# A change to a kernel

A Trainium2 kernel in raw Bass. Each change is traced through the code before it is run; then its result is given, and at the end why.

## The inputs

From the reference program:

~~~python
D_MODEL = 1024
BATCH = 1
SEQ = 2048
DEPTH = 1
DEC_BATCH = 8
DEC_SEQ = 1
PAST_LEN = 2048
PAGE_SIZE = 128
HEAD_DIM = 64
N_HEADS = 8
D_ATT = N_HEADS * HEAD_DIM
D_CONV = D_MODEL - D_ATT
D_MIX = D_ATT + D_CONV
DILATED_CFGS = ((128, 1), (512, 4), (2048, 16))
WIN_MAX = max(w for w, _ in DILATED_CFGS)
ATT_BLK = 128
CONV_W = 31
NUM_BUCKETS = 32
MAX_DISTANCE = WIN_MAX
N_GROUPS = 4
EXPERTS_PER_GROUP = 8
N_EXPERTS = N_GROUPS * EXPERTS_PER_GROUP
TOP_K = 2
D_EXPERT = 512
EXPERT_BLK = 128
EPS = 1e-6
NEG_INF = -1e30
D_IN = 3 * D_ATT + 2 * D_CONV
kernel_name = 'hybrid_dilated_attn_conformer_conv_hmoe_step'
_drawn_inputs = setup_inputs
def setup_inputs(seed: int = 0) -> dict:
    key = jax.random.key(seed)
    ks = jax.random.split(key, 26)
    nrm = lambda k, s, sc: jax.random.normal(k, s, jnp.float32) * sc
    D = D_MODEL
    return {
        'x_prompt': nrm(ks[0], (BATCH, SEQ, D), 1.0),
        'x_sample': nrm(ks[1], (DEC_BATCH, DEC_SEQ, D), 1.0),
        'cache_k': nrm(ks[2], (DEPTH, DEC_BATCH, WIN_MAX, N_HEADS, HEAD_DIM), 1.0),
        'cache_v': nrm(ks[3], (DEPTH, DEC_BATCH, WIN_MAX, N_HEADS, HEAD_DIM), 1.0),
        'state_conv': nrm(ks[4], (DEPTH, DEC_BATCH, CONV_W - 1, D_CONV), 0.5),
        'c_prompt': nrm(ks[5], (BATCH, D), 1.0),
        'c_sample': nrm(ks[6], (DEC_BATCH, D), 1.0),
        'rel_bias': nrm(ks[7], (NUM_BUCKETS, N_HEADS), 0.1),
        'w_ada': nrm(ks[8], (DEPTH, D, 6 * D), 0.5 * D ** -0.5),
        'b_ada': nrm(ks[9], (DEPTH, 6 * D), 0.01),
        'g_norm1': 1.0 + nrm(ks[10], (DEPTH, D), 0.01),
        'w_in': nrm(ks[11], (DEPTH, D, D_IN), D ** -0.5),
        'conv_w': nrm(ks[12], (DEPTH, CONV_W, D_CONV), CONV_W ** -0.5),
        'conv_b': nrm(ks[13], (DEPTH, D_CONV), 0.01),
        'ln_g': 1.0 + nrm(ks[14], (DEPTH, D_CONV), 0.01),
        'ln_b': nrm(ks[15], (DEPTH, D_CONV), 0.01),
        'w_out': nrm(ks[16], (DEPTH, D_MIX, D), D_MIX ** -0.5),
        'g_norm2': 1.0 + nrm(ks[17], (DEPTH, D), 0.01),
        'w_router_group': nrm(ks[18], (DEPTH, D, N_GROUPS), D ** -0.5),
        'b_router_group': nrm(ks[19], (DEPTH, N_GROUPS), 0.01),
        'w_router_expert': nrm(ks[20], (DEPTH, D, N_EXPERTS), D ** -0.5),
        'b_router_expert': nrm(ks[21], (DEPTH, N_EXPERTS), 0.01),
        'w_expert_gate': nrm(ks[22], (DEPTH, N_EXPERTS, D, D_EXPERT), D ** -0.5),
        'w_expert_up': nrm(ks[23], (DEPTH, N_EXPERTS, D, D_EXPERT), D ** -0.5),
        'w_expert_down': nrm(ks[24], (DEPTH, N_EXPERTS, D_EXPERT, D), D_EXPERT ** -0.5),
        'g_final': 1.0 + nrm(ks[25], (D,), 0.01),
    }
def setup_inputs(seed=0):
    import zlib
    import numpy as np
    out = dict(_drawn_inputs(seed))
    spreads = {}
    factors = {'rel_bias': 8.0,
     'b_ada': 3.798,
     'g_norm1': 5.799,
     'conv_b': 8.0,
     'ln_g': 8.0,
     'ln_b': 8.0,
     'g_norm2': 7.69,
     'b_router_group': 8.0,
     'b_router_expert': 15.304,
     'g_final': 32.063}
    for name, (base, spread) in spreads.items():
        noise = np.random.default_rng([zlib.crc32(name.encode()), seed]).standard_normal(out[name].shape)
        drawn = base * np.exp(spread * noise) if base else spread * noise
        out[name] = jnp.asarray(drawn.astype(out[name].dtype))
    for name, factor in factors.items():
        out[name] = (out[name] * factor).astype(out[name].dtype)
    return out
~~~

## The kernel

This version passes the check below. Parts that the changes do not touch are left out, as marked.

~~~python
from contextlib import ExitStack
import math
import numpy as np
import concourse.bass as bass
import concourse.mybir as mybir
from concourse.alu_op_type import AluOpType as ALU
F32 = mybir.dt.float32
I32 = mybir.dt.int32
U32 = mybir.dt.uint32
ACT = mybir.ActivationFunctionType
AX = mybir.AxisListType
ds = bass.ds
P = 128
SEQ = 2048
DEC = 8
D = 1024
KD = D // P
# ... lines 18 to 21 left out
KC = DCONV // P
# ... lines 23 to 30 left out
NEXP = GROUPS * PER
# ... lines 32 to 35 left out
TILES = SEQ // P
ALLT = TILES + 1
ROWS = SEQ + DEC
CAP = (ROWS + P - 1) // P * P
MAXBLK = NEXP + (2 * ROWS) // P
# ... lines 41 to 62 left out
    dec = np.zeros((P, 3 * P + 3))
# ... lines 64 to 92 left out
def decoder_step(nc, t, const_at, stop_after=99):
    with ExitStack() as whole:
# ... lines 95 to 97 left out
        def const(name, rows=P):
            n, w = const_at[name]
            return K[0:rows, n:n + w]
        scratch = {
# ... lines 102 to 104 left out
            "dec": nc.dram_tensor("decode_rows", [4, DEC, DATT], F32).ap(),
# ... lines 106 to 110 left out
            "mix": nc.dram_tensor("decode_mix", [DEC, D], F32).ap(),
            "x2": nc.dram_tensor("x2_rows", [ROWS, D], F32).ap(),
            "h2": nc.dram_tensor("h2_rows", [ROWS, D], F32).ap(),
            "slot": nc.dram_tensor("slot_tokens", [NEXP * CAP, 1], I32).ap(),
            "y": nc.dram_tensor("expert_rows", [MAXBLK * P, D], F32).ap(),
# ... lines 116 to 142 left out
    def sem(name):
        mine.append(nc.alloc_semaphore(name))
        return mine[-1]
# ... lines 146 to 150 left out
def setup_and_modulation(nc, t, dr, const, K, state, WIN_SB):
    NCH = 6 * D // 512
    with ExitStack() as ctx:
        def sb(name, shape, dt=F32):
            return ctx.enter_context(nc.sbuf_tensor(name, shape, dt))
        def ps(name, shape):
            return ctx.enter_context(nc.psum_tensor(name, shape, F32))
        sem = stage_semaphores(nc, ctx)
        CN = sb("CN", [P, D])
# ... lines 160 to 166 left out
        VE = sb("VE", [HEADS, 3 * VEC])
        Z = sb("Z", [P, NEXP * CAP // P], I32)
        TP = ps("TP0", [P, KD, P])
        MP = ps("MP0", [P, 2, 512])
        BP = ps("BP0", [P, 4, 512])
# ... lines 172 to 180 left out
        with nc.Block() as block:
# ... lines 182 to 243 left out
            def _(pe):
                pe.wait_ge(consts_in, 16)
                pe.wait_ge(silu_ready, 1)
                for k in range(KD):
                    last = nc.tensor.transpose(TP[:, k], CN[:, k * P:(k + 1) * P], const("ident"))
# ... lines 249 to 264 left out
def input_projection(nc, t, dr, const, WIN_SB):
    with ExitStack() as ctx:
        def sb(name, shape, dt=F32):
            return ctx.enter_context(nc.sbuf_tensor(name, shape, dt))
        def ps(name, shape):
            return ctx.enter_context(nc.psum_tensor(name, shape, F32))
        sem = stage_semaphores(nc, ctx)
        GAIN, SHIFT, G1 = sb("GAIN", [P, 2, D]), sb("SHIFT", [P, 2, D]), sb("G1", [P, D])
        X, SQ, H, HT = sb("X", [P, D]), sb("SQ", [P, D]), sb("H", [P, D]), sb("HT", [P, KD, P])
        SSQ, MS, RSTD = sb("SSQ", [P, 1]), sb("MS", [P, 1]), sb("RSTD", [P, 1])
        SIG, GLU = sb("SIG", [P, DCONV]), sb("GLU", [P, DCONV])
        QKV = sb("QKV", [P, 3, DATT])
        CW, TAPW = sb("CW", [TAPS + 1, DCONV]), sb("TAPW", [P, KC, TAPS + 1])
        GEXT = sb("GEXT", [P, KC, TAPS - 1 + P])
        CONV = sb("CONV", [P, KC, P])
        TP = ps("TP1", [P, KD, P])
        PJ = ps("PJ", [P, 5, 512])
        GT = ps("GT", [P, KC, P])
        mods_in, gain_ready, taps_in = sem("mods_in"), sem("gain_ready"), sem("taps_in")
        taps_psum, taps_ready, ext_zero = sem("taps_psum"), sem("taps_ready"), sem("ext_zero")
        x_in, ssq_ready, ms_ready, rstd_ready = sem("x_in"), sem("ssq_ready"), sem("ms_ready"), sem("rstd_ready")
# ... lines 286 to 292 left out
        DECT = TILES
        dec = dr["dec"]
        cache = t["cache_k"], t["cache_v"]
        newc = t["new_k_sample"], t["new_v_sample"]
        with nc.Block() as block:
            @block.sync
            def _(sp):
# ... lines 300 to 310 left out
                with sp.Fori(2, TILES) as i:
                    row, conv_at = sp.snap(i * P), sp.snap((i - 2) * P)
# ... lines 313 to 329 left out
            def _(pool):
                pool.memset(GEXT[:, :, 0:TAPS - 1], 0.0).then_inc(ext_zero, 1)
                def scale(tile):
                    pool.wait_ge(ssq_ready, tile + 1)
                    pool.tensor_tensor(MS[:], SSQ[:], const("eps"), ALU.add).then_inc(ms_ready, 1)
                    pool.wait_ge(ms_ready, tile + 1)
                    pool.tensor_tensor(RSTD[:], MS[:], const("neghalf"), ALU.pow).then_inc(rstd_ready, 1)
# ... lines 337 to 344 left out
            def _(act):
# ... lines 346 to 351 left out
                def squares(tile, rows):
                    act.wait_ge(x_in, tile * 16 + 16)
                    nc.scalar.activation(SQ[0:rows], X[0:rows], ACT.Square, scale=D ** -0.5, accum_out=SSQ[0:rows]).then_inc(ssq_ready, 1)
# ... lines 355 to 365 left out
                with act.Fori(0, TILES - 1) as i:
                    row = act.snap(i * P)
# ... lines 368 to 435 left out
            def _(pe):
                pe.wait_ge(taps_in, 32)
                for c in range(KC):
                    last = nc.tensor.transpose(GT[:, c, 0:TAPS + 1], CW[:, c * P:(c + 1) * P], const("ident")[0:TAPS + 1, 0:TAPS + 1])
# ... lines 440 to 442 left out
                def project(tile):
                    pe.wait_ge(h_ready, tile + 1)
                    for k in range(KD):
                        mm = nc.tensor.transpose(TP[:, k], H[:, k * P:(k + 1) * P], const("ident"))
                    mm.then_inc(h_turned, 1)
                    pe.wait_ge(ht_ready, tile + 1)
                    for n, col in enumerate(columns):
                        if n == 2:
                            pe.wait_ge(qkv_ready, tile * 3 + 1)
                        for k in range(KD):
                            mm = nc.tensor.matmul(PJ[:, n], HT[:, k], WIN_SB[:, k, col:col + 512], start=k == 0, stop=k == KD - 1)
                        mm.then_inc(chunk_done, 1)
# ... lines 455 to 457 left out
                        mm = nc.tensor.transpose(GT[:, c], GLU[:, c * P:(c + 1) * P], const("ident"))
# ... lines 459 to 473 left out
def prompt_attention(nc, t, dr, const):
# ... lines 475 to 485 left out
    HH = HEADS // 2
# ... lines 487 to 489 left out
    def rounds(engine, body, parts):
        g = 0
        while g < BLOCKS:
            end = g + 1
            while g > 1 and end < BLOCKS and all(shape[end][n] == shape[g][n] for n in parts):
                end += 1
            if end == g + 1:
                body(g, *shape[g])
            else:
                with engine.Fori(g, end) as i:
                    body(i, *shape[g])
            g = end
    def wait(engine, signal, value):
        if not (isinstance(value, int) and value <= 0):
            engine.wait_ge(signal, value)
    with ExitStack() as ctx:
        def sb(name, shape, dt=F32):
            return ctx.enter_context(nc.sbuf_tensor(name, shape, dt))
        def ps(name, shape):
            return ctx.enter_context(nc.psum_tensor(name, shape, F32))
        sem = stage_semaphores(nc, ctx)
# ... lines 511 to 522 left out
        TQ, OP = ps("TQ", [P, HH, P]), ps("OP", [P, DATT])
# ... lines 524 to 530 left out
        o_out, ml_out, loading, spreading = sem("o_out"), sem("ml_out"), sem("loading"), sem("spreading")
        with nc.Block() as block:
            @block.sync
            def _(sp):
# ... lines 535 to 538 left out
                def load(g, seg, j):
# ... lines 540 to 562 left out
            def _(pool):
# ... lines 564 to 586 left out
                for n, seg in enumerate(segments):
                    last = seg[2] - 1 if n == len(segments) - 1 else seg[2]
# ... lines 589 to 597 left out
            def _(dve):
# ... lines 599 to 623 left out
                def round_(g, b, before, nk, behind):
                    maxima(g, b, nk)
                    if before == 2:
                        for u in (2, 3):
                            dve.wait_ge(p_turned, g * 4 + u - 3)
                            nc.vector.tensor_copy(PTS[:, u], TB[u % 2][:]).then_inc(last_pt, 1)
                    if behind:
                        take_qk(g + 1, behind)
# ... lines 632 to 634 left out
            def _(act):
# ... lines 636 to 656 left out
                def round_(g, b, before, nk, behind):
                    if before:
                        take_probs(g - 1, before)
                    exponentials(g, nk)
                    if before:
                        take_rows(g - 1)
# ... lines 663 to 666 left out
            def _(pe):
# ... lines 668 to 670 left out
                        mm = nc.tensor.transpose(TQ[:, h], QN[:, h * P:(h + 1) * P], const("ident"))
# ... lines 672 to 677 left out
                        mm = nc.tensor.transpose(TB[u][:, n], KN[:, k, pair * P:(pair + 1) * P], const("ident"))
# ... lines 679 to 692 left out
                        mm = nc.tensor.transpose(TB[u % 2][:, n], PR[head // HH][:, head % HH, k * P:(k + 1) * P], const("ident"))
# ... lines 694 to 705 left out
                def round_(g, b, before, nk, behind):
# ... lines 707 to 730 left out
def decode_mixers(nc, t, dr, const, state):
    TS = TAPS - 1
    KEYS = 3 * P
    BH = DEC * HEADS
    with ExitStack() as ctx:
        def sb(name, shape, dt=F32):
            return ctx.enter_context(nc.sbuf_tensor(name, shape, dt))
        def ps(name, shape):
            return ctx.enter_context(nc.psum_tensor(name, shape, F32))
        sem = stage_semaphores(nc, ctx)
        R = sb("DROWS", [DEC, 4, DATT])
# ... lines 742 to 748 left out
        ST, CWR = sb("ST", [4 * TS, 2, DCONV]), sb("CWR", [4 * TS, DCONV])
        WL, CB, LG, LB = sb("WL", [DEC, DCONV]), sb("CB", [DEC, DCONV]), sb("LGD", [DEC, DCONV]), sb("LBD", [DEC, DCONV])
        CVN, BS, MV, VE, RS, TH = sb("CVN", [DEC, DCONV]), sb("BSD", [DEC, 6]), sb("MVD", [DEC, 2]), sb("VED", [DEC, 1]), sb("RSD", [DEC, 1]), sb("THD", [DEC, DCONV])
        MIX = sb("MIXD", [DEC, D])
        STP, PTP, OD, OR, CP = ps("STP", [BH, 3, P]), ps("PTP", [P, 3, BH]), ps("OD", [HEADS, DATT]), ps("OR", [P, DATT]), ps("CP", [DEC, DCONV])
        rows_in, conv_in, k_in, v_in = sem("rows_in"), sem("conv_in"), sem("dk_in"), sem("dv_in")
        mul_done, red_done, s_turned, s0_done, n0_out, n0_in = sem("mul_done"), sem("red_done"), sem("s_turned"), sem("s0_done"), sem("n0_out"), sem("n0_in")
        step, exp_ready, p0_ready, p0_out, p8_in = sem("softmax_step"), sem("dexp_ready"), sem("p0_ready"), sem("p0_out"), sem("p8_in")
# ... lines 757 to 761 left out
        with nc.Block() as block:
# ... lines 763 to 878 left out
            def _(pe):
# ... lines 880 to 882 left out
                for n in range(2):
                    mm = nc.tensor.matmul(CP[:], const("tapsum", 4 * TS)[:, n * DEC:(n + 1) * DEC], ST[:, n], start=n == 0, stop=n == 1)
                mm.then_inc(conv_sum, 1)
                pe.wait_ge(red_done, DEC + 1)
                for n in range(3):
                    mm = nc.tensor.transpose(STP[:, n], SC[:, n], const("ident"))
                mm.then_inc(s_turned, 1)
                pe.wait_ge(p0_ready, 1)
                for n in range(3):
                    mm = nc.tensor.transpose(PTP[:, n], SS[:, n * P:(n + 1) * P], const("ident")[0:BH, 0:BH])
                mm.then_inc(p_turned, 1)
                with pe.Fori(0, DEC) as b:
                    pe.wait_ge(pb_ready, b + 1)
                    pe.wait_ge(v_in, b * 48 + 48)
                    for n in range(3):
                        mm = nc.tensor.matmul(OD[:], PB[:, n], CV[:, n], start=n == 0, stop=n == 2)
                    mm.then_inc(od_done, 1)
# ... lines 900 to 905 stand in the diff
        def ps(name, shape):
            return ctx.enter_context(nc.psum_tensor(name, shape, F32))
        sem = stage_semaphores(nc, ctx)
        NR = GROUPS + NEXP
        WO = sb("WO", [P, KD, D])
        GATE, GAIN, SHIFT, G2 = sb("GATE2", [P, 2, D]), sb("GAIN2", [P, 2, D]), sb("SHIFT2", [P, 2, D]), sb("G2", [P, D])
        LNG, LNB, WR, BR = sb("LNG", [P, DCONV]), sb("LNB", [P, DCONV]), sb("WR", [P, KD, NR]), sb("BR", [P, NR])
        NB, ST, CC, X = sb("NB", [P, 3, DATT]), sb("STAT", [P, 3, 2 * HEADS]), sb("CC", [P, KC, P]), sb("X3", [P, D])
        BM, BE, BW, BT, BD, BRC = (sb("BM", [P, HEADS]), sb("BE", [P, 3, HEADS]), sb("BW", [P, 3, HEADS]), sb("BT", [P, 3, HEADS]), sb("BD", [P, HEADS]), sb("BRC", [P, HEADS]))
        BS, MV, VE, RS, Y, TH = sb("BS3", [P, 6]), sb("MV3", [P, 2]), sb("VE3", [P, 1]), sb("RS3", [P, 1]), sb("Y3", [P, DCONV]), sb("TH3", [P, DCONV])
        MIX, MT = sb("MIX", [P, D]), sb("MT", [P, KD, P])
        X2, SQ, SSQ, MS, RSTD, H2, H2T = sb("X2", [P, D]), sb("SQ3", [P, D]), sb("SSQ3", [P, 1]), sb("MS3", [P, 1]), sb("RSTD3", [P, 1]), sb("H2", [P, D]), sb("H2T", [P, KD, P])
        LOG, G8, GM, GI, GF, NG = sb("LOG", [P, NR]), sb("G8", [P, 8]), sb("GM", [P, 8]), sb("GI", [P, 8], U32), sb("GF", [P, 1]), sb("NG", [P, 1])
        GE, ZG, OG, LS, L8, V8, I8, I2 = (sb("GE", [P, GROUPS]), sb("ZG", [P, 1]), sb("OG", [P, GROUPS]), sb("LS", [P, GROUPS, PER]), sb("L8", [P, PER]),
                                          sb("V8", [P, 8]), sb("I8", [P, 8], U32), sb("I2", [P, 2]))
        DV, EV, DEN, W1, EID, OH, A, RSEL, R2, SLOT = (sb("DV", [P, 1]), sb("EV", [P, 1]), sb("DEN", [P, 1]), sb("W1R", [P, 2]), sb("EID", [P, 2]), sb("OH", [P, 2, NEXP]),
                                                       sb("AR", [P, NEXP]), sb("RSEL", [P, 2, NEXP]), sb("R2", [P, 2]), sb("SLOT", [P, 2], U32))
# ... lines 923 to 929 stand in the diff
            sem("astep"), sem("exp_b"), sem("att_ready"), sem("conv_turned"), sem("bn_done"), sem("ln_rs"), sem("y_norm"), sem("y_ready"), sem("th3_ready"), sem("mix3_ready"))
        mix_turned, mt_ready, proj_done, x2_half, x2_ready, ssq_ready, rstd_half, rstd_ready, h2_half, h2_ready = (
            sem("mix_turned"), sem("mt_ready"), sem("proj_done"), sem("x2_half"), sem("x2_ready"), sem("ssq3_ready"), sem("rstd3_half"), sem("rstd3_ready"), sem("h2_half"), sem("h2_ready"))
        h2_turned, h2t_ready, logits_done, rstep, gmax_ready, group_exp, gap_ready, gap_exp, picked, rank_done, counted, slot_ready = (
# ... lines 934 to 940 stand in the diff
            @block.sync
            def _(sp):
                for n, (dst, part) in enumerate(((GATE, 2), (GAIN, 4), (SHIFT, 3))):
# ... lines 944 to 946 left out
                sp.dma_start(LNG[:], t["ln_g"].to_broadcast([P, DCONV])).then_inc(mods_in, 16)
                sp.dma_start(LNB[:], t["ln_b"].to_broadcast([P, DCONV])).then_inc(mods_in, 16)
# ... lines 949 to 983 stand in the diff
            def _(pool):
                pool.iota(state["token"][:], [[P, ALLT]], base=0, channel_multiplier=1).then_inc(preset, 1)
                pool.memset(CNT[:], 0.0).then_inc(preset, 1)
                pool.memset(G8[:], -3e38).then_inc(preset, 1)
                def normalise(i):
                    pool.wait_ge(bn_done, i * 2 + 2)
                    pool.tensor_tensor(VE[:], MV[:, 1:2], const("eps"), ALU.add).then_inc(ln_rs, 1)
                    pool.wait_ge(ln_rs, i * 2 + 1)
                    pool.tensor_tensor(RS[:], VE[:], const("neghalf"), ALU.pow).then_inc(ln_rs, 1)
                    pool.wait_ge(y_norm, i * 2 + 1)
                    pool.tensor_tensor(Y[:], Y[:], LNG[:], ALU.mult).then_inc(y_norm, 1)
                    pool.wait_ge(y_norm, i * 2 + 2)
                    pool.tensor_tensor(Y[:], Y[:], LNB[:], ALU.add).then_inc(y_ready, 1)
                def scale(i):
                    pool.wait_ge(ssq_ready, i + 1)
                    pool.tensor_tensor(MS[:], SSQ[:], const("eps"), ALU.add).then_inc(rstd_half, 1)
                    pool.wait_ge(rstd_half, i + 1)
                    pool.tensor_tensor(RSTD[:], MS[:], const("neghalf"), ALU.pow).then_inc(rstd_ready, 1)
                def place(i, rows):
                    pool.tensor_copy(TOK[:], state["token"][:, ds(i, 1)]).then_inc(tok_ready, 1)
                    pool.wait_ge(tok_ready, i + 1)
                    pool.wait_ge(slot_ready, i + 1)
                    pool.sem_inc(placing, 1)
                    for n in range(2):
                        pool.indirect_dma_start(dr["slot"], bass.IndirectOffsetOnAxis(ap=SLOT[0:rows, n:n + 1], axis=0),
                                                TOK[0:rows], None).then_inc(slot_out, 16)
# ... lines 1010 to 1027 stand in the diff
                def branch_weights(i):
                    act.wait_ge(astep, i * 5 + 2)
                    nc.scalar.activation(BW[:], BE[:], ACT.Exp).then_inc(exp_b, 1)
                def swish(i):
                    act.wait_ge(y_ready, i + 1)
                    nc.scalar.activation(TH[:], Y[:], ACT.Tanh, scale=0.5).then_inc(th_ready, 1)
                def take_mix(i):
                    act.wait_ge(mix_turned, i + 1)
                    nc.scalar.copy(MT[:, 0:KD // 2], TPS[:, 0:KD // 2])
                    nc.scalar.mul(MT[:, KD // 2:], TPS[:, KD // 2:], 0.5).then_inc(mt_ready, 1)
                def squares(i, rows):
                    act.wait_ge(x2_ready, i + 1)
# ... lines 1040 to 1046 stand in the diff
                    act.wait_ge(gap_ready, i + 1)
                    nc.scalar.activation(EV[:], DV[:], ACT.Exp).then_inc(gap_exp, 1)
# ... lines 1049 to 1077 stand in the diff
                    return nc.vector.scalar_tensor_tensor(out=out, in0=in0, scalar=scalar, in1=in1, op0=op0, op1=op1)
                def mix(i):
                    dve.wait_ge(br_in, i * 32 + 32)
                    nc.vector.tensor_reduce(BM[:], ST[:, :, 0:HEADS].rearrange("p b h -> p h b"), AX.X, ALU.max).then_inc(astep, 1)
                    dve.wait_ge(astep, i * 5 + 1)
                    nc.vector.tensor_tensor(BE[:], ST[:, :, 0:HEADS], BM[:, None, :].to_broadcast([P, 3, HEADS]), ALU.subtract).then_inc(astep, 1)
                    dve.wait_ge(conv_turned, i + 1)
                    nc.vector.bn_stats(BS[:], CP[:].rearrange("p c t -> p (c t)")).then_inc(bn_done, 1)
# ... lines 1086 to 1091 left out
                    nc.vector.tensor_reduce(BD[:], BT[:].rearrange("p b h -> p h b"), AX.X, ALU.add).then_inc(astep, 1)
# ... lines 1093 to 1095 left out
                    nc.vector.tensor_scalar(Y[:], CP[:].rearrange("p c t -> p (c t)"), MV[:, 0:1], RS[:], ALU.subtract, ALU.mult).then_inc(y_norm, 1)
# ... lines 1097 to 1101 left out
                    dve.wait_ge(att_half, i * 3 + 2)
                    nc.vector.tensor_tensor(NB[:, 0], NB[:, 0], NB[:, 1], ALU.add).then_inc(att_half, 1)
                    dve.wait_ge(att_half, i * 3 + 3)
# ... lines 1105 to 1131 stand in the diff
                    nc.vector.tensor_scalar(NG[:], GM[:, 0:1], -1.0, None, ALU.mult).then_inc(gmax_ready, 1)
                    step(nc.vector.max_index(GI[:], GM[:], G8[:]))
                    step(nc.vector.tensor_copy(GF[:], GI[:, 0:1]))
                    step(nc.vector.tensor_scalar(OG[:], const("iota")[:, 0:GROUPS], GF[:], None, ALU.is_equal))
                    step(nc.vector.tensor_tensor(LS[:], LOG[:, GROUPS:].rearrange("p (g e) -> p g e", e=PER), OG[:, :, None].to_broadcast([P, GROUPS, PER]), ALU.mult))
                    step(nc.vector.tensor_reduce(L8[:], LS[:].rearrange("p g e -> p e g"), AX.X, ALU.add))
                    nc.vector.memset(PAUSE[:], 0.0)
                    step(nc.vector.max(V8[:], L8[:]))
                    nc.vector.tensor_tensor(DV[:], V8[:, 1:2], V8[:, 0:1], ALU.subtract).then_inc(gap_ready, 1)
                    step(nc.vector.max_index(I8[:], V8[:], L8[:]))
                    assert at[0] == RST
                def choose(i):
# ... lines 1144 to 1147 left out
                    nc.vector.tensor_tensor(OH[:], const("iota")[:, None, :].to_broadcast([P, 2, NEXP]), EID[:, :, None].to_broadcast([P, 2, NEXP]), ALU.is_equal).then_inc(cstep, 1)
# ... lines 1149 to 1157 left out
                    nc.vector.tensor_copy(state["weight"][:, ds(i, 1)] if not isinstance(i, int) else state["weight"][:, i:i + 1], W1[:, None, :]).then_inc(w_done, 1)
                    nc.vector.tensor_copy(state["expert"][:, ds(i, 1)] if not isinstance(i, int) else state["expert"][:, i:i + 1], EID[:, None, :]).then_inc(w_done, 1)
                def rank(i, rows):
                    dve.wait_ge(rank_done, i + 1)
                    nc.vector.tensor_tensor(CNT[0:rows], CNT[0:rows], A[0:rows], ALU.add).then_inc(counted, 1)
                    nc.vector.tensor_tensor(RSEL[:], OH[:], RP[:, None, :].to_broadcast([P, 2, NEXP]), ALU.mult).then_inc(kstep, 1)
                    dve.wait_ge(kstep, i * 3 + 1)
                    nc.vector.tensor_reduce(R2[:], RSEL[:], AX.X, ALU.add).then_inc(kstep, 1)
                    dve.wait_ge(kstep, i * 3 + 2)
                    nc.vector.tensor_copy(state["rank"][:, ds(i, 1)] if not isinstance(i, int) else state["rank"][:, i:i + 1], R2[:, None, :]).then_inc(kstep, 1)
                    dve.wait_ge(slot_free, i + 1)
                    stt(SLOT[:], EID[:], float(CAP), R2[:], ALU.mult, ALU.add).then_inc(slot_ready, 1)
                    dve.wait_ge(counted, i + 1)
                dve.wait_ge(mods_in, 16 * 11)
                stt(GAIN[:, 0], GAIN[:, 0], 1.0, G2[:], ALU.add, ALU.mult).then_inc(gain_ready, 1)
# ... lines 1173 to 1200 stand in the diff
            def _(pe):
                def turn_conv(i):
                    pe.wait_ge(cc_in, i * 16 + 16)
                    if not (isinstance(i, int) and i == 0):
                        pe.wait_ge(y_norm, i * 2)
                    for c in range(KC):
                        mm = nc.tensor.transpose(CP[:, c], CC[:, c], const("ident"))
                    mm.then_inc(conv_turned, 1)
                def turn_mix(i, dec=False):
                    if dec:
                        pe.wait_ge(cc_in, 16 * ALLT)
                    else:
                        pe.wait_ge(mix_ready, i + 1)
                        pe.wait_ge(att_ready, i + 1)
                    for k in range(KD):
                        mm = nc.tensor.transpose(TPS[:, k], MIX[:, k * P:(k + 1) * P], const("ident"))
                    mm.then_inc(mix_turned, 1)
                def project(i):
                    pe.wait_ge(mt_ready, i + 1)
                    if not (isinstance(i, int) and i == 0):
                        pe.wait_ge(x2_half, i)
                    for n in range(D // 512):
                        for k in range(KD):
                            mm = nc.tensor.matmul(OP[:, n * 512:(n + 1) * 512], MT[:, k], WO[:, k, n * 512:(n + 1) * 512], start=k == 0, stop=k == KD - 1)
# ... lines 1225 to 1236 stand in the diff
                def ranks(i, rows):
                    pe.wait_ge(picked, i + 1)
                    if not (isinstance(i, int) and i == 0):
                        pe.wait_ge(counted, i)
# ... lines 1241 to 1268 stand in the diff
        def sb(name, shape, dt=F32):
            return ctx.enter_context(nc.sbuf_tensor(name, shape, dt))
        def ps(name, shape):
            return ctx.enter_context(nc.psum_tensor(name, shape, F32))
        sem = stage_semaphores(nc, ctx)
        W1, W3, W2 = sb("W1E", [P, KD, DEXP]), sb("W3E", [P, KD, DEXP]), sb("W2E", [P, KF, D])
        fetching = sem("fetching")
        NOROWS = sb("NOROWS", [P, D])
        norows_set, norows_out = sem("norows_set"), sem("norows_out")
        IDX, XG, XT = sb("IDX", [P, 1], I32), sb("XG", [P, D]), sb("XT", [P, KD, P])
        S, G, GT, Y = sb("SE", [P, DEXP]), sb("GE5", [P, DEXP]), sb("GTE", [P, KF, P]), sb("YE", [P, D])
        XP, AP_, BP, GP, YP = ps("XP", [P, KD, P]), ps("AE", [P, DEXP]), ps("BE5", [P, DEXP]), ps("GP", [P, KF, P]), ps("YP", [P, D])
        w1_in, w3_in, w2_in, idx_in, x_in = sem("gate_w_in"), sem("up_w_in"), sem("down_w_in"), sem("idx_in"), sem("xg_in")
# ... lines 1282 to 1287 left out
        step, table_ready = sem("table_step"), sem("table_ready")
# ... lines 1289 to 1321 left out
        with nc.Block() as block:
# ... lines 1323 to 1337 left out
            def _(pool):
                def gather(b):
                    pool.wait_ge(x_turned, b + 1)
                    pool.sem_inc(fetching, 1)
                    pool.indirect_dma_start(XG[:], None, dr["h2"], bass.IndirectOffsetOnAxis(ap=IDX[:].bitcast(U32), axis=0)).then_inc(x_in, 16)
                pool.wait_ge(table_ready, 1)
                with pool.Fori(0, NEXP) as e:
                    first, end = bounds(pool, e)
                    with pool.Fori(first, end) as b:
                        slot = nc.s_assert_within(pool.snap(e * CAP + (b - first) * P), 0, NEXP * CAP - P,
                                                  skip_runtime_bounds_check_because="an expert's blocks stay inside its CAP slots")
                        pool.dma_start(IDX[:], dr["slot"][ds(slot, P), :]).then_inc(idx_in, 16)
                        pool.wait_ge(idx_in, b * 16 + 16)
                        gather(b)
                        pool.wait_ge(x_in, b * 16 + 16)
                blocks = pool.value_load(table[0:1, 2 * NEXP - 1:2 * NEXP], min_val=1, max_val=MAXBLK)
                gather(blocks)
            @block.scalar
            def _(act):
                act.sem_inc(y_out, 16)
# ... lines 1358 to 1370 stand in the diff
                        row = act.snap(b * P)
                        act.wait_ge(a_done, b + 2)
                        nc.scalar.activation(S[:], AP_[:], ACT.Silu).then_inc(s_ready, 1)
# ... lines 1374 to 1376 left out
                        nc.scalar.copy(Y[:, 0:D // 2], YP[:, 0:D // 2]).then_inc(y_left, 1)
                        act.wait_ge(y_left, b + 2)
                        act.wait_ge(y_right, b + 2)
                        act.dma_start(dr["y"][ds(row, P)], Y[:]).then_inc(y_out, 16)
                        act.sem_inc(norows_out, 16)
                act.wait_ge(norows_out, MAXBLK * 16)
                act.wait_ge(y_out, blocks * 16 + 16)
                act.sem_inc(y_left, 1)
# ... lines 1385 to 1408 left out
                        mm = nc.tensor.transpose(XP[:, k], XG[:, k * P:(k + 1) * P], const("ident"))
# ... lines 1410 to 1427 left out
                            mm = nc.tensor.transpose(GP[:, k], G[:, k * P:(k + 1) * P], const("ident"))
# ... lines 1429 to 1437 left out
def combine_and_normalise(nc, t, dr, const, state):
    with ExitStack() as ctx:
        def sb(name, shape, dt=F32):
            return ctx.enter_context(nc.sbuf_tensor(name, shape, dt))
        sem = stage_semaphores(nc, ctx)
        GATE, GF = sb("GATE6", [P, 2, D]), sb("GF6", [P, D])
        X, Y1, Y2, V, OUT, SQ = (sb("X6", [P, 2, D]), sb("Y16", [P, 2, D]), sb("Y26", [P, 2, D]), sb("V6", [P, 2, D]), sb("OUT6", [P, 2, D]), sb("SQ6", [P, D]))
        SSQ, MS, RSTD, DST = sb("SSQ6", [P, 2]), sb("MS6", [P, 2]), sb("RSTD6", [P, 2]), sb("DST6", [P, 2, 2], U32)
        fetching = sem("fetching6")
        mods_in = sem("mods6_in")
        x_in, y1_in, y2_in, out_out = ([sem(f"{n}6_{p}") for p in range(2)] for n in ("x_in", "y1_in", "y2_in", "out_out"))
        dst_ready, first_scaled, both_added, gated, sum_ready, ssq_ready, rstd_half, rstd_ready, out_ready = (
            sem("dst_ready"), sem("first_scaled"), sem("both_added"), sem("gated"), sem("sum_ready"), sem("ssq6"), sem("rstd6_half"), sem("rstd6"), sem("out6"))
        DECT = TILES
# ... lines 1452 to 1454 left out
        with nc.Block() as block:
            @block.sync
            def _(sp):
# ... lines 1458 to 1462 left out
                with sp.Fori(0, PAIRS - 1) as i:
                    for p in range(2):
                        row, ahead = sp.snap((i * 2 + p) * P), sp.snap((i * 2 + p + 2) * P)
# ... lines 1466 to 1479 left out
            def _(pool):
# ... lines 1481 to 1486 left out
                def scale(p, tile):
                    pool.wait_ge(ssq_ready, tile + 1)
                    pool.tensor_tensor(MS[:, p:p + 1], SSQ[:, p:p + 1], const("eps"), ALU.add).then_inc(rstd_half, 1)
                    pool.wait_ge(rstd_half, tile + 1)
                    pool.tensor_tensor(RSTD[:, p:p + 1], MS[:, p:p + 1], const("neghalf"), ALU.pow).then_inc(rstd_ready, 1)
# ... lines 1492 to 1503 left out
            def _(act):
# ... lines 1505 to 1510 left out
                def squares(p, tile, rows):
                    act.wait_ge(sum_ready, tile + 1)
                    nc.scalar.activation(SQ[0:rows], V[0:rows, p], ACT.Square, scale=D ** -0.5, accum_out=SSQ[0:rows, p:p + 1]).then_inc(ssq_ready, 1)
# ... lines 1514 to 1586 left out
~~~

## The check

Each version is built for the chip and then run in the instruction-level simulator with its race detector on. The run must end, and the outputs must be finite and agree with the reference within bounds. A version can fail by a data race, a semaphore race, a deadlock, NaN or inf, wrong values, a read of memory that it has not written, or a refusal by the build. The simulator fills memory that was never written with NaN and refuses most reads of bytes that still belong to an earlier tile.

## Change 1, to the kernel above

~~~diff
--- before.py
+++ after.py
@@ -900,6 +900,22 @@
                     pe.wait_ge(om_ready, b + 1)
                     nc.tensor.matmul(OR[:], const("ones", HEADS), OM[:], start=True, stop=True).then_inc(or_done, 1)
 def output_projection_and_routing(nc, t, dr, const, state):
+    def rounds(engine, body):
+        for i in range(-1, 3):
+            body(i)
+        with engine.Fori(3, TILES - 2) as i:
+            body(i)
+        for i in range(TILES - 2, ALLT + 3):
+            body(i)
+    def there(tile, last=TILES):
+        return not isinstance(tile, int) or 0 <= tile <= last
+    def wait(engine, signal, value):
+        if not (isinstance(value, int) and value <= 0):
+            engine.wait_ge(signal, value)
+    def rows_of(tile):
+        return DEC if isinstance(tile, int) and tile == TILES else P
+    def which_of(tile):
+        return 1 if isinstance(tile, int) and tile == TILES else 0
     with ExitStack() as ctx:
         def sb(name, shape, dt=F32):
             return ctx.enter_context(nc.sbuf_tensor(name, shape, dt))
@@ -923,7 +939,8 @@
         CNT, PAUSE, TOK = sb("CNT", [P, NEXP]), sb("PAUSE3", [P, 1]), sb("TOK", [P, 1], I32)
         placing = sem("placing")
         tok_ready = sem("tok_ready")
-        CP, TPS, OP, LP, RP, NP_ = ps("CP3", [P, KC, P]), ps("TPS3", [P, KD, P]), ps("OP3", [P, D]), ps("LP", [P, NR]), ps("RP", [P, NEXP]), ps("NP", [P, NEXP])
+        CP, TPS, HPS, OP, SMALL = ps("CP3", [P, KC, P]), ps("TPS3", [P, KD, P]), ps("HPS3", [P, KD, P]), ps("OP3", [P, D]), ps("SMALL", [P, NR + 2 * NEXP])
+        LP, RP, NP_ = SMALL[:, 0:NR], SMALL[:, NR:NR + NEXP], SMALL[:, NR + NEXP:]
         weights_in, mods_in, gain_ready, preset = sem("w3_in"), sem("mods3_in"), sem("gain3_ready"), sem("preset")
         br_in, cc_in, x_in = sem("br_in"), sem("cc_in"), sem("x3_in")
         astep, exp_b, att_ready, conv_turned, bn_done, ln_rs, y_norm, y_ready, th_ready, mix_ready = (
@@ -934,7 +951,7 @@
             sem("h2_turned"), sem("h2t_ready"), sem("logits_done"), sem("rstep"), sem("gmax_ready"), sem("group_exp"), sem("gap_ready"), sem("gap_exp"), sem("picked"),
             sem("rank_done"), sem("counted"), sem("slot_ready"))
         att_half, cstep, w_done, kstep = sem("att_half"), sem("choose_step"), sem("w_done"), sem("rank_step")
-        slot_free = sem("slot_free")
+        slot_free, logits_taken, loading = sem("slot_free"), sem("logits_taken"), sem("loading3")
         x2_out, h2_out, slot_out, count_psum, count_ready = sem("x2_out"), sem("h2_out"), sem("slot_out"), sem("count_psum"), sem("count_ready")
         DECT = TILES
         with nc.Block() as block:
@@ -949,35 +966,39 @@
                 sp.dma_start(BR[:, 0:GROUPS], t["b_router_group"].to_broadcast([P, GROUPS])).then_inc(mods_in, 16)
                 sp.dma_start(BR[:, GROUPS:], t["b_router_expert"].to_broadcast([P, NEXP])).then_inc(mods_in, 16)
                 def load(i, row):
+                    if not isinstance(i, int):
+                        sp.sem_inc(loading, 1)
                     sp.dma_start(NB[:], dr["num"].rearrange("b s c -> s b c")[ds(row, P)]).then_inc(br_in, 16)
                     sp.dma_start(ST[:], dr["stat"].rearrange("b s c -> s b c")[ds(row, P)]).then_inc(br_in, 16)
                     sp.dma_start(CC[:], dr["conv"].rearrange("(c p) s -> p c s", p=P)[:, :, ds(row, P)]).then_inc(cc_in, 16)
+                def round_(i):
+                    row, behind, ahead = ((i * P, (i - 1) * P, (i + 2) * P) if isinstance(i, int) else
+                                          (sp.snap(i * P), sp.snap((i - 1) * P), sp.snap((i + 2) * P)))
+                    taken = i + 2 if isinstance(i, int) else sp.snap(i + 2)
+                    if isinstance(i, int) and i + 1 == DECT:
+                        sp.wait_ge(mix_turned, TILES)
+                        sp.dma_start(MIX[0:DEC], dr["mix"]).then_inc(cc_in, 16)
+                    if there(i - 1):
+                        sp.wait_ge(x2_ready, i)
+                        n = rows_of(i - 1)
+                        sp.dma_start(dr["x2"][ds(behind, n)], X2[0:n]).then_inc(x2_out, 16)
+                    if there(i):
+                        n = rows_of(i)
+                        src = t["x_sample"][:, 0] if n == DEC else t["x_prompt"][0, ds(row, P)]
+                        sp.dma_start(X[0:n], src).then_inc(x_in, 16)
+                    if there(i + 2, TILES - 1):
+                        wait(sp, conv_turned, taken)
+                        wait(sp, att_ready, taken)
+                        load(i + 2, ahead)
+                    if there(i - 1):
+                        sp.wait_ge(h2_ready, i)
+                        n = rows_of(i - 1)
+                        sp.dma_start(dr["h2"][ds(behind, n)], H2[0:n]).then_inc(h2_out, 16)
                 load(0, 0)
-                sp.dma_start(X[:], t["x_prompt"][0, 0:P]).then_inc(x_in, 16)
                 sp.dma_start(WR[:, :, 0:GROUPS], t["w_router_group"][0].rearrange("(k p) n -> p k n", p=P)).then_inc(weights_in, 16)
                 sp.dma_start(WR[:, :, GROUPS:], t["w_router_expert"][0].rearrange("(k p) n -> p k n", p=P)).then_inc(weights_in, 16)
                 sp.dma_start(WO[:], t["w_out"][0].rearrange("(k p) n -> p k n", p=P)).then_inc(weights_in, 16)
-                with sp.Fori(1, TILES) as i:
-                    row, behind = sp.snap(i * P), sp.snap((i - 1) * P)
-                    sp.wait_ge(conv_turned, i)
-                    sp.wait_ge(att_ready, i)
-                    load(i, row)
-                    sp.wait_ge(x2_ready, i)
-                    sp.dma_start(X[:], t["x_prompt"][0, ds(row, P)]).then_inc(x_in, 16)
-                    sp.dma_start(dr["x2"][ds(behind, P)], X2[:]).then_inc(x2_out, 16)
-                    sp.wait_ge(h2_ready, i)
-                    sp.dma_start(dr["h2"][ds(behind, P)], H2[:]).then_inc(h2_out, 16)
-                sp.wait_ge(mix_turned, TILES)
-                sp.dma_start(MIX[0:DEC], dr["mix"]).then_inc(cc_in, 16)
-                sp.wait_ge(x2_ready, TILES)
-                sp.dma_start(X[0:DEC], t["x_sample"][:, 0]).then_inc(x_in, 16)
-                sp.dma_start(dr["x2"][SEQ - P:SEQ], X2[:]).then_inc(x2_out, 16)
-                sp.wait_ge(h2_ready, TILES)
-                sp.dma_start(dr["h2"][SEQ - P:SEQ], H2[:]).then_inc(h2_out, 16)
-                sp.wait_ge(x2_ready, ALLT)
-                sp.dma_start(dr["x2"][SEQ:], X2[0:DEC]).then_inc(x2_out, 16)
-                sp.wait_ge(h2_ready, ALLT)
-                sp.dma_start(dr["h2"][SEQ:], H2[0:DEC]).then_inc(h2_out, 16)
+                rounds(sp, round_)
                 sp.wait_ge(x2_out, 16 * ALLT + 16)
                 sp.wait_ge(h2_out, 16 * ALLT + 16)
             @block.gpsimd
@@ -1010,18 +1031,21 @@
                     pool.wait_ge(slot_out, i * 32 + 32)
                     pool.sem_inc(slot_free, 1)
                 pool.wait_ge(mods_in, 16 * 11)
-                normalise(0)
-                normalise(1)
-                scale(0)
-                with pool.Fori(1, TILES - 1) as i:
-                    normalise(i + 1)
-                    scale(i)
-                    place(i - 1, P)
-                scale(TILES - 1)
-                place(TILES - 2, P)
-                scale(DECT)
-                place(TILES - 1, P)
-                place(DECT, DEC)
+                def round_(i):
+                    if there(i - 1):
+                        n = rows_of(i - 1)
+                        pool.wait_ge(x2_half, i)
+                        pool.wait_ge(x_in, i * 16)
+                        pool.tensor_tensor(X2[0:n], X2[0:n], X[0:n], ALU.add).then_inc(x2_ready, 1)
+                    if there(i + 1, TILES - 1):
+                        normalise(i + 1)
+                    if there(i - 1):
+                        scale(i - 1)
+                        pool.wait_ge(h2_half, i)
+                        pool.tensor_tensor(H2[0:n], H2[0:n], SHIFT[0:n, which_of(i - 1)], ALU.add).then_inc(h2_ready, 1)
+                    if there(i - 3):
+                        place(i - 3, rows_of(i - 3))
+                rounds(pool, round_)
                 pool.wait_ge(slot_out, 16 * 2 * ALLT)
             @block.scalar
             def _(act):
@@ -1040,7 +1064,7 @@
                     nc.scalar.activation(SQ[0:rows], X2[0:rows], ACT.Square, scale=D ** -0.5, accum_out=SSQ[0:rows]).then_inc(ssq_ready, 1)
                 def take_h2(i):
                     act.wait_ge(h2_turned, i + 1)
-                    nc.scalar.copy(H2T[:], TPS[:]).then_inc(h2t_ready, 1)
+                    nc.scalar.copy(H2T[:], HPS[:]).then_inc(h2t_ready, 1)
                 def route_exps(i):
                     act.wait_ge(gmax_ready, i + 1)
                     nc.scalar.activation(GE[:], LOG[:, 0:GROUPS], ACT.Exp, bias=NG[:], scale=1.0, accum_out=ZG[:]).then_inc(group_exp, 1)
@@ -1049,29 +1073,20 @@
                 act.sem_inc(x2_out, 16)
                 act.sem_inc(h2_out, 16)
                 act.sem_inc(slot_free, 1)
-                branch_weights(0)
-                swish(0)
-                take_mix(0)
-                branch_weights(1)
-                swish(1)
-                squares(0, P)
-                take_mix(1)
-                with act.Fori(1, TILES - 1) as i:
-                    take_h2(i - 1)
-                    route_exps(i - 1)
-                    branch_weights(i + 1)
-                    swish(i + 1)
-                    squares(i, P)
-                    take_mix(i + 1)
-                take_h2(TILES - 2)
-                route_exps(TILES - 2)
-                squares(TILES - 1, P)
-                take_mix(DECT)
-                take_h2(TILES - 1)
-                route_exps(TILES - 1)
-                squares(DECT, DEC)
-                take_h2(DECT)
-                route_exps(DECT)
+                def round_(i):
+                    if there(i + 1, TILES - 1):
+                        branch_weights(i + 1)
+                    if there(i - 1):
+                        squares(i - 1, rows_of(i - 1))
+                    if there(i + 1, TILES - 1):
+                        swish(i + 1)
+                    if there(i + 1):
+                        take_mix(i + 1)
+                    if there(i - 1):
+                        take_h2(i - 1)
+                    if there(i - 2):
+                        route_exps(i - 2)
+                rounds(act, round_)
             @block.vector
             def _(dve):
                 def stt(out, in0, scalar, in1, op0, op1):
@@ -1105,27 +1120,28 @@
                     nc.vector.tensor_tensor(MIX[:, 0:DATT], NB[:, 0], NB[:, 2], ALU.add).then_inc(att_ready, 1)
                     dve.wait_ge(th_ready, i + 1)
                     stt(MIX[:, DATT:], TH[:], 1.0, Y[:], ALU.add, ALU.mult).then_inc(mix_ready, 1)
-                def residual(i, rows, which):
+                def gated(i, rows, which):
                     dve.wait_ge(proj_done, i + 1)
-                    dve.wait_ge(x_in, i * 16 + 16)
                     dve.wait_ge(x2_out, i * 16 + 16)
+                    wait(dve, h2_half, i)
                     nc.vector.tensor_tensor(X2[0:rows], OP[0:rows], GATE[0:rows, which], ALU.mult).then_inc(x2_half, 1)
-                    dve.wait_ge(x2_half, i + 1)
-                    nc.vector.tensor_tensor(X2[0:rows], X2[0:rows], X[0:rows], ALU.add).then_inc(x2_ready, 1)
+                def norm(i, rows, which):
                     dve.wait_ge(rstd_ready, i + 1)
                     dve.wait_ge(h2_out, i * 16 + 16)
+                    wait(dve, h2_turned, i)
                     stt(H2[0:rows], X2[0:rows], RSTD[0:rows], GAIN[0:rows, which], ALU.mult, ALU.mult).then_inc(h2_half, 1)
-                    dve.wait_ge(h2_half, i + 1)
-                    nc.vector.tensor_tensor(H2[0:rows], H2[0:rows], SHIFT[0:rows, which], ALU.add).then_inc(h2_ready, 1)
-                RST = 10
+                def take_logits(i):
+                    dve.wait_ge(logits_done, i + 1)
+                    wait(dve, rank_done, i)
+                    nc.vector.tensor_tensor(LOG[:], LP[:], BR[:], ALU.add).then_inc(logits_taken, 1)
+                RST = 9
                 def route(i):
                     at = [0]
                     def step(ins):
                         at[0] += 1
                         ins.then_inc(rstep, 1)
                         dve.wait_ge(rstep, i * RST + at[0])
-                    dve.wait_ge(logits_done, i + 1)
-                    step(nc.vector.tensor_tensor(LOG[:], LP[:], BR[:], ALU.add))
+                    dve.wait_ge(logits_taken, i + 1)
                     step(nc.vector.tensor_copy(G8[:, 0:GROUPS], LOG[:, 0:GROUPS]))
                     nc.vector.memset(PAUSE[:], 0.0)
                     step(nc.vector.max(GM[:], G8[:]))
@@ -1173,28 +1189,22 @@
                 stt(GAIN[0:DEC, 1], GAIN[0:DEC, 1], 1.0, G2[0:DEC], ALU.add, ALU.mult).then_inc(gain_ready, 1)
                 dve.wait_ge(gain_ready, 2)
                 dve.wait_ge(preset, 3)
-                mix(0)
-                dve.wait_ge(mix_turned, 1)
-                mix(1)
-                residual(0, P, 0)
-                with dve.Fori(1, TILES - 1) as i:
-                    route(i - 1)
-                    choose(i - 1)
-                    dve.wait_ge(mix_turned, i + 1)
-                    mix(i + 1)
-                    residual(i, P, 0)
-                    rank(i - 1, P)
-                route(TILES - 2)
-                choose(TILES - 2)
-                residual(TILES - 1, P, 0)
-                rank(TILES - 2, P)
-                route(TILES - 1)
-                choose(TILES - 1)
-                residual(DECT, DEC, 1)
-                rank(TILES - 1, P)
-                route(DECT)
-                choose(DECT)
-                rank(DECT, DEC)
+                def round_(i):
+                    if there(i - 1):
+                        gated(i - 1, rows_of(i - 1), which_of(i - 1))
+                    if there(i - 2):
+                        take_logits(i - 2)
+                    if there(i - 3):
+                        rank(i - 3, rows_of(i - 3))
+                    if there(i + 1, TILES - 1):
+                        wait(dve, mix_turned, i + 1)
+                        mix(i + 1)
+                    if there(i - 1):
+                        norm(i - 1, rows_of(i - 1), which_of(i - 1))
+                    if there(i - 2):
+                        route(i - 2)
+                        choose(i - 2)
+                rounds(dve, round_)
                 dve.wait_ge(count_psum, 1)
                 nc.vector.tensor_copy(state["count"][:], NP_[:]).then_inc(count_ready, 1)
             @block.tensor
@@ -1225,12 +1235,12 @@
                     mm.then_inc(proj_done, 1)
                 def logits(i):
                     pe.wait_ge(h2_ready, i + 1)
-                    if not (isinstance(i, int) and i == DECT):
-                        pe.wait_ge(mt_ready, i + 2)
                     for k in range(KD):
-                        mm = nc.tensor.transpose(TPS[:, k], H2[:, k * P:(k + 1) * P], const("ident"))
+                        mm = nc.tensor.transpose(HPS[:, k], H2[:, k * P:(k + 1) * P], const("ident"))
                     mm.then_inc(h2_turned, 1)
                     pe.wait_ge(h2t_ready, i + 1)
+                    wait(pe, logits_taken, i)
+                    wait(pe, kstep, i * 3 - 3)
                     for k in range(KD):
                         mm = nc.tensor.matmul(LP[:], H2T[:, k], WR[:, k], start=k == 0, stop=k == KD - 1)
                     mm.then_inc(logits_done, 1)
@@ -1241,28 +1251,22 @@
                         pe.wait_ge(kstep, i * 3)
                     nc.tensor.matmul(RP[:], const("before", rows), A[0:rows], start=True, stop=False)
                     nc.tensor.matmul(RP[:], const("ones"), CNT[:], start=False, stop=True).then_inc(rank_done, 1)
-                turn_conv(0)
-                turn_mix(0)
-                turn_conv(1)
-                pe.wait_ge(weights_in, 48)
-                project(0)
-                turn_mix(1)
-                with pe.Fori(1, TILES - 1) as i:
-                    logits(i - 1)
-                    turn_conv(i + 1)
-                    project(i)
-                    ranks(i - 1, P)
-                    turn_mix(i + 1)
-                logits(TILES - 2)
-                project(TILES - 1)
-                ranks(TILES - 2, P)
-                turn_mix(DECT, dec=True)
-                logits(TILES - 1)
-                project(DECT)
-                ranks(TILES - 1, P)
-                logits(DECT)
-                ranks(DECT, DEC)
+                def round_(i):
+                    if there(i + 1, TILES - 1):
+                        turn_conv(i + 1)
+                    if there(i):
+                        if isinstance(i, int) and i == 0:
+                            pe.wait_ge(weights_in, 48)
+                        project(i)
+                    if there(i + 1):
+                        turn_mix(i + 1, dec=isinstance(i, int) and i + 1 == DECT)
+                    if there(i - 1):
+                        logits(i - 1)
+                    if there(i - 2):
+                        ranks(i - 2, rows_of(i - 2))
+                rounds(pe, round_)
                 pe.wait_ge(counted, ALLT)
+                pe.wait_ge(kstep, ALLT * 3)
                 nc.tensor.matmul(NP_[:], const("ones"), CNT[:], start=True, stop=True).then_inc(count_psum, 1)
 def experts(nc, t, dr, const, state):
     with ExitStack() as ctx:
@@ -1358,13 +1362,13 @@
                 act.sem_inc(y_left, 1)
                 act.wait_ge(table_ready, 1)
                 blocks = act.value_load(table[0:1, 2 * NEXP - 1:2 * NEXP], min_val=1, max_val=MAXBLK)
-                act.wait_ge(norows_set, 1)
-                with act.Fori(blocks, MAXBLK) as b:
-                    act.dma_start(dr["y"][ds(act.snap(b * P), P)], NOROWS[:]).then_inc(norows_out, 16)
                 def take_x(b):
                     act.wait_ge(x_turned, b + 2)
                     nc.scalar.copy(XT[:], XP[:]).then_inc(xt_ready, 1)
                 take_x(0)
+                act.wait_ge(norows_set, 1)
+                with act.Fori(blocks, MAXBLK) as b:
+                    act.dma_start(dr["y"][ds(act.snap(b * P), P)], NOROWS[:]).then_inc(norows_out, 16)
                 with act.Fori(0, NEXP) as e:
                     first, end = bounds(act, e)
                     with act.Fori(first, end) as b:
~~~

### Trace

1. Hunks in order.
- Helpers `rounds`, `there`, `wait`, `rows_of`, `which_of`: rounds -1..2 static, 3..13 in `Fori`, 14..19 static.
- PSUM: new `HPS`; `LP`, `RP`, `NP_` become column slices of `SMALL` [P, 100].
- Semaphores `logits_taken` and `loading` are added.
- SP: loads and stores recast as rounds; `x_in`, `x2_out`, `h2_out`, `cc_in`.
- Pool: the additions of `X` and `SHIFT` move here from DVE; `place` is three tiles behind.
- ACT: reordered; `take_h2` reads `HPS`.
- DVE: `residual` splits into `gated` and `norm`; `take_logits` is split from `route`; RST 10 to 9; `rank` comes a round later.
- PE: `logits` uses `HPS` with new waits; rounds; a final `kstep` wait.
- Experts: the `NOROWS` loop moves after `take_x(0)`.

2. Space. `CP` is 2048 bytes (one bank), `TPS`, `HPS`, `OP` 4096 each, `SMALL` 400: 14,736 of 16,384. In that order every start is bank-aligned, and `OP`'s 512-column halves each fit a bank. SBUF gets no new tensor.

3. Coverage. There are 17 tiles. The dynamic range 3..13 makes every `there` true: i-3 is 0..10, i+2 at most 15. Tail: `project(16)` at 16, `logits(16)` at 17, `ranks(16)` and `route(16)` at 18, `rank(16)` and `place(16)` at 19, which is the last value of `range(14, 20)`. Nothing is skipped or repeated.

4. RST. Remaining `step` calls: G8 copy, max GM, max_index GI, GF, OG, LS, L8, max V8, max_index I8. That is nine, agreeing with `assert at[0] == RST`. Lines 1144-1147 of `choose` are left out.

5. Does the shared `SMALL` bank collide? PE's order on it is logits(t) in round t+1, then ranks(t-1).
- `take_logits(t)` waits `logits_done` t+1 and `rank_done` t, so `LP` is read after ranks(t-1) has written.
- The next PE write is logits(t+1), held by `logits_taken` t+1 and `kstep` 3t. The latter means rank(t-1) has read `RP`.
- First trips: logits(0) in round 1 has both waits skipped and no prior reader; logits(1) in round 2 waits `logits_taken` 1; ranks(0) waits `picked` 1, which follows `take_logits(0)`.
- Last: ranks(16) waits `picked` 17, `kstep` 48; `NP_` waits `counted` 17 and `kstep` 51.
No overlap of PE and DVE remains.

6. Does `start=True` on `RP` damage unread `LP`? ranks(t-1) clears the bank's written-bits while `LP` for tile t is still unread. The Trainium skill's PSUM page states that a first matmul clears bits, not data, and that unwritten bytes stay readable by VectorE. Within each group, the eight `LP` matmuls and the two `RP` matmuls are consecutive on PE, so no group is interrupted by the other's clearing. The values survive.

7. Other PSUM. `HPS`: logits(t) writes after PE itself waited `h2t_ready` t in logits(t-1). The removed `mt_ready` i+2 wait protected the sharing of `TPS`, which has ended. `TPS`: turn_mix(i+1) follows project(i), which waited `mt_ready` i+1, so take_mix(i) is complete. `OP`: project(i) waits `x2_half` i, so gated(i-1) has read it. `CP` keeps its `y_norm` wait.

8. `X2` with Pool as writer. gated(t): `proj_done`, `x2_out` t*16+16 (store of t-1 landed), `h2_half` t (norm(t-1) read it). ACT's read in squares(t-1) precedes `ssq_ready`, then `rstd_ready`, which norm(t-1) awaited. Pool adds after `x2_half` t+1 and `x_in` 16(t+1). squares and the SP store follow `x2_ready`. The dropped DVE wait `x_in` now stands on Pool, the actual reader. X reload for tile i waits `x2_ready` i, after Pool read the old tile. Tile 16 uses rows 0..7 throughout, and both Pool inputs are in SBUF.

9. `H2`. norm(t) waits `h2_out` 16t+16 and `h2_turned` t, so the store and PE's transposes of t-1 are done. Pool adds `SHIFT` after `h2_half` t+1; its `mods_in` wait of 176 covers `SHIFT`. PE and SP wait `h2_ready`. `RSTD` is rewritten by scale(t) only after Pool saw `h2_half` t.

10. Routing state across rounds. choose(t) runs in round t+2, rank(t) in round t+3 before choose(t+1), so `OH`, `A`, `EID` survive. `LOG` is rewritten by take_logits(t+1) in round t+3, after choose(t) on DVE. ACT reads `LOG` in route_exps(t); it issues that read ahead of the `EV` exponential. Whether choose(t) waits `group_exp` is in left-out lines, but choose still precedes the next `LOG` write exactly as in the old order, so that pairing is unaltered. `SLOT` is guarded by `slot_free`.

11. Deadlock, middle round i=5. DVE: gated(4) needs project(4) from PE round 4 and x2 store 3 from SP round 4; take_logits(3) needs logits(3) and ranks(2), both PE round 4; rank(2) needs place(1) from Pool round 4. mix(6) needs load(6) from SP round 4, turn_conv(6), branch_weights(6), normalise(6), swish(6).
- Pool reaches normalise(6) after adding X2(4), fed by gated(4); ACT reaches swish(6) after squares(4), fed by that add.
- PE project(5) needs take_mix(5) and `x2_half` 5; turn_mix(6) needs mix(6); logits(4) needs norm(4), Pool's add, `logits_taken` 4, `kstep` 9, all DVE round 5 or earlier.
- ACT take_h2(4), then route_exps(3) serves route(3) after norm(4). ranks(3) comes last.
No cycle appears.

12. Ends. Round -1: SP issues tile 0 and weights, then waits `conv_turned` 1 and `att_ready` 1, which need only tile 0. Round 15: SP waits `mix_turned` 16 from PE round 14, loads MIX; `cc_in` reaches 16*17 as turn_mix(16) expects.

13. Semaphore counting with several DMAs. Each later load of `br_in`, `cc_in`, `x_in` follows an event after the earlier wait (`att_ready`, `conv_turned`, `x2_ready`), so increments of two tiles do not mix. `x2_out` and `h2_out` likewise have one store in flight. `loading` has no printed waiter.

14. Experts. `take_x(0)` waits `x_turned` 2; no printed line makes that depend on the padding stores, though the PE lines there are partly left out. The padding rows and block rows of `y` are disjoint, and the final `norows_out` count of MAXBLK*16 is unchanged.

15. Weighing. No fault was found. The riskiest access is `LP` in a bank that ranks(t-1) writes before `LP` is read; `wait(dve, rank_done, i)` closes it. A remaining doubt is in left-out lines such as `choose`. The forecast is a pass.

Verdict before the run: it passes the check (chance of passing: 87 in 100).

### Result

The version passed the check.

## Why change 1 passed

A near version failed with a data race:

~~~text
PsumBankConflict: PSUM bank conflict (core 0): DVE READ(SMALL) and the earlier PE WRITE(SMALL) both use PSUM bank 7, partitions 0-31, and nothing orders them: the earlier instruction is PE instruction #3238 and engine DVE is only synchronized with PE instructions through #3236.
Prior Instruction I-4282 :  PE Matmult out=[dt.float32@SMALL_set+36:[[100, 128], [1, 32]]] in=[dt.float32@CNT_set:[[32, 128], [1, 32]], dt.float32@K_set+256:[[4613, 128], [1, 128]]] start_tensor_calc=False stop_tensor_calc=True tile_size=(128, 128) tile_position=(0, 0)  update:S[rank_done]++1
[cut]
~~~

From that version to this one:

~~~diff
--- before.py
+++ after.py
@@ -1133,4 +1133,5 @@
                 def take_logits(i):
                     dve.wait_ge(logits_done, i + 1)
+                    wait(dve, rank_done, i)
                     nc.vector.tensor_tensor(LOG[:], LP[:], BR[:], ALU.add).then_inc(logits_taken, 1)
                 RST = 9
@@ -1240,4 +1241,5 @@
                     pe.wait_ge(h2t_ready, i + 1)
                     wait(pe, logits_taken, i)
+                    wait(pe, kstep, i * 3 - 3)
                     for k in range(KD):
                         mm = nc.tensor.matmul(LP[:], H2T[:, k], WR[:, k], start=k == 0, stop=k == KD - 1)
@@ -1265,4 +1267,5 @@
                 rounds(pe, round_)
                 pe.wait_ge(counted, ALLT)
+                pe.wait_ge(kstep, ALLT * 3)
                 nc.tensor.matmul(NP_[:], const("ones"), CNT[:], start=True, stop=True).then_inc(count_psum, 1)
 def experts(nc, t, dr, const, state):
~~~

It holds because `LP`, `RP` and `NP_` are slices of one tensor, `SMALL`, in PSUM bank 7, and every PE write there is now ordered against every DVE read. The rule comes from the message and from the PSUM page of the Trainium skill: a bank is guarded by bank and quadrant, not by address.

On PE, logits of tile t is followed directly by ranks of tile t-1. In the near version `take_logits` waited only for `logits_done`, so DVE could read `LP` while `RP` was being written. The message names that pair: a DVE read of `SMALL` against the `CNT` matmul at `SMALL_set+36` that updates `rank_done`. DVE is synchronized through #3236, likely the last logits matmul, and the conflict is #3238. `wait(dve, rank_done, i)` closes it.

The last of the other two lines closes the opposite direction at the loop's end, which the printed message does not show (not run separately). `wait(pe, kstep, i * 3 - 3)` asks that rank of two tiles earlier has read `RP`, which the wait for `h2_ready` in `logits` already gives: `h2_ready` follows `h2_half` from norm, and norm comes after that `rank` in the same DVE round. `pe.wait_ge(kstep, ALLT * 3)` is needed because `counted` is incremented before `RSEL` reads `RP`.

On a chip. No chip run of this version is shown, and a pass in the simulator leaves that open.

The trace in hindsight. The forecast was right. Step 5 decided it: both directions in the shared bank, with first and last trips and the values `kstep` 48 and 51, all of which recount. Step 2 puts `SMALL` at byte 14,336, which is bank 7, as the message says. Step 6 correctly separates cleared bits from data. Step 10 rests partly on the left-out lines of `choose`, and step 14 on left-out PE lines of `experts`; both say so. The pass settles those doubts for the simulator only.

To carry over. When separate PSUM tensors are packed into one bank, check every PE write there against every DVE read of any slice, in both directions and at the loop's end; a semaphore that covers only its own slice's producer is not enough.
